# A change to a kernel

A Trainium2 kernel in raw Bass. Each change is traced through the code before it is run; then its result is given, and at the end why.

## The inputs

From the reference program:

~~~python
D_MODEL = 2048
BATCH = 1
SEQ = 256
DEPTH = 1
N_MIXERS = 2
HEAD_DIM = 128
GDN_QK_HEADS = D_MODEL // HEAD_DIM
GDN_V_HEADS = 2 * GDN_QK_HEADS
GDN_CONV = 4
GDN_CHUNK = 64
GDN_DQK = GDN_QK_HEADS * HEAD_DIM
GDN_DV = GDN_V_HEADS * HEAD_DIM
GDN_CONV_CH = 2 * GDN_DQK + GDN_DV
GDN_IN = GDN_CONV_CH + GDN_DV + 2 * GDN_V_HEADS
NSA_Q_HEADS = D_MODEL // HEAD_DIM
NSA_KV_HEADS = NSA_Q_HEADS // 4
NSA_GROUP = NSA_Q_HEADS // NSA_KV_HEADS
N_BRANCH = 3
CMP_LEN = 32
CMP_STRIDE = 16
SLC_LEN = 64
SLC_TOP = 16
WINDOW = 512
NSA_QBLOCK = 64
NSA_DQ = NSA_Q_HEADS * HEAD_DIM
NSA_DKV = NSA_KV_HEADS * HEAD_DIM
NSA_IN = NSA_DQ + 6 * NSA_DKV + NSA_Q_HEADS * N_BRANCH
_FF_RAW = -(-8 * D_MODEL // 3)
D_FF = -(-_FF_RAW // 256) * 256
ROPE_THETA = 10000.0
POS_OFFSET_MAX = 32768
LN_EPS = 1e-5
NORM_EPS = 1e-6
ALPHA_DN = (2 * DEPTH) ** 0.25
BETA_DN = (8 * DEPTH) ** -0.25
CHUNK = 64
CONV_WIDTH = D_MODEL
CONV_K = 3
SSM_WIDTH = D_MODEL // 2
SSM_GROUP = 16
SSM_STATE = 64
def setup_inputs(seed=0):
    out = dict(first_inputs(seed))
    for name, value in second_inputs(seed + 1).items():
        if name != "x":
            out[name + "_2"] = value
    return out
def setup_inputs(seed=0):
    import zlib
    import numpy as np
    out = dict(_drawn_inputs(seed))
    spreads = {}
    factors = {'mod_b': 4.884,
     'ln_b': 3.617,
     'gdn_norm_w': 3.353,
     'norm_g_2': 5.887,
     'a_re_2': 64.0,
     'a_im_2': 64.0,
     'log_dt_2': 64.0,
     'b_re_2': 64.0,
     'b_im_2': 64.0,
     'c_re_2': 64.0,
     'c_im_2': 64.0,
     'b_glu_2': 200.0,
     'final_g_2': 22.039,
     'd_skip_2': 4.817,
     'w_glu_2': 7.005,
     'w_out_b_2': 4.262}
    for name, (base, spread) in spreads.items():
        noise = np.random.default_rng([zlib.crc32(name.encode()), seed]).standard_normal(out[name].shape)
        drawn = base * np.exp(spread * noise) if base else spread * noise
        out[name] = __import__('jax').numpy.asarray(drawn.astype(out[name].dtype))
    for name, factor in factors.items():
        out[name] = (out[name] * factor).astype(out[name].dtype)
    return out
~~~

## The kernel

This version passes the check below. Parts that the changes do not touch are left out, as marked.

~~~python
import math
from contextlib import ExitStack
import concourse.bass as bass
import concourse.mybir as mybir
F32 = mybir.dt.float32
F32R = mybir.dt.float32r
ALU = mybir.AluOpType
ACT = mybir.ActivationFunctionType
P = 128
T = 256
TT = T // P
D = 2048
KD = D // P
NH = 32
NQK = 16
NIT = NQK // 2
VH = 4
GQ, GK, GV, GZ, GB, GA = 0, 2048, 4096, 8192, 12288, 12320
FF = 5632
KF = FF // P
PAIRS = 32
ALPHA = 2.0 ** 0.25
LN_EPS = 1e-5
EPS = 1e-6
LEVELS = (2, 4, 8, 16, 32)
BIG = -1.0e30
V_MODB, V_C, V_FG = 0, 96, 112
V_LNG, V_LNB, V_NG, V_CW2 = 128, 160, 192, 208
V_CW = 256
V_NW, V_BGLU, V_DSK = 512, 513, 521
V_ROWS = (128, 128, 128, 128, 17)
def order(*names):
    return {n: i + 1 for i, n in enumerate(names)}
PEO = order("ssq", "rows", "gram", "ktok", "vt1", *[f"{a}{s}" for s in LEVELS for a in ("x", "tx")],
            "u32", "x64", "ux64", "v0", "md0", "s", "o0", "r", "qs", "v1", "o1", "md1")
VO = order("qn", "qkn", "dt", "lt", "lm", "at", "us1", "tc",
           *[f"{a}{s}" for s in LEVELS for a in (("x", "t", "us") if s < 32 else ("x", "t"))],
           "x64", "u64", "md0", "o0", "rhs1", "o1", "oz", "md1", "on", "og")
AO = order("rnq", "rn", "exp", "kg", "vtok", "u1", "z", *[f"u{s}" for s in LEVELS], "v0", "s", "qs", "v1", "qkv", "rstd")
GO = order("rowm")
LN_QSCALE = -0.5 * math.log(128.0)
N_VEC = 12
NCH = 24
N_GDN = NCH * (NIT + 1)
RING = 3
PAUSE = (3, 4, 23)
PIECES = ((0, 2), (2, 4), (4, 8), (8, 12), (12, 16))
FIRST_PAUSE = (1, 4, 23)
LATE = NIT * 8 + 24
LATE_AT = {12: 3, 13: 4, 14: 5, 15: 6, 16: 7}
CK_FF = 40
CK_FB = CK_FF + 16
CK_FD = CK_FB + 24 * (KF // 4 - 1)
CK_HYB = CK_FD + 8
CK_MIX = CK_HYB + 32
CK_GA = CK_MIX + 128
CK_GLU = CK_GA + 8
CK_TAIL = CK_GLU + 8
CK_LAST = CK_TAIL + 3 * 28
CK_O = CK_LAST + 20
CK_END = CK_O + 32
AHEAD = 3
LAST_DOWN = ((0, 0), (0, 1), (1, 0), (1, 1), (0, 2), (1, 2), (0, 3), (1, 3))
W_GDN = 128 * (NIT + 1)
def out_chunk(t):
    if t < 8:
        return t // 2 % 2, 12 + 2 * (t // 4) + t % 2, t in (5, 7)
    return 2 + (t - 8) // 16, (t - 8) % 16, (t - 8) % 16 == 15
FIRST = [(g, 2 * c + i) for c in range(4) for g in range(3) for i in range(2)]
def chunk_of(g, n):
    return FIRST[n] if isinstance(g, int) and g == 0 else (n // 8, n % 8)
def gdn_bytes(g, n):
    return sum(32 if chunk_of(g, m)[0] == 0 else 16 for m in range(n % 4, n + 1, 4))
C_V, C_BG, C_CG, C_ZA, C_U, C_ZB, C_GA, C_GB = 0, 2048, 4096, 6144, 8192, 9216, 10240, 12288
MAGIC = 12582912.0
LN2_HI = 0.693359375
LN2_LO = math.log(2.0) - LN2_HI
TURN = (6.28125, 0.0019350051879882812, 2 * math.pi - 6.28125 - 0.0019350051879882812)
AO0 = 1
# ... lines 80 to 87 stand in the diff
        return [("mod", t) for t in range(a, b)]
    def chunk(n):
        return [("chunk", n)]
    def cols(s):
        return [("cols", s)]
    return [
        chunk(0) + mods(9, 11) + chunk(1) + mods(11, 12) + chunk(2) + cols(2) + chunk(3) + mods(12, 16)
        + chunk(4) + cols(3) + chunk(5) + mods(16, 18),
        chunk(6) + mods(18, 19) + chunk(7) + mods(19, 20) + chunk(8) + cols(4) + chunk(9) + mods(20, 24)
        + chunk(10) + cols(5) + chunk(11) + mods(24, 26),
        chunk(12) + mods(26, 28) + chunk(13) + cols(6) + chunk(14) + mods(28, 29) + chunk(15) + mods(29, 32) + cols(7)
        + chunk(16) + chunk(17),
        [("chunk", n) for n in range(18, NCH)],
    ]
def loads_order():
    def beside(first, until, *at):
        return [x for t in range(first, until) for x in [("mod", t)] + [("chunk", n) for n, m in at if m == t]]
    return [
        [("chunk", 0)] + beside(9, 18, (1, 9), (2, 10), (3, 11), (4, 14), (5, 15)),
        [("chunk", 6)] + beside(18, 26, (7, 18), (8, 19), (9, 19), (10, 22), (11, 23)),
        [("chunk", 12)] + beside(26, 32, (13, 26), (14, 27), (15, 28), (16, 31), (17, 31)),
        [("chunk", n) for n in range(18, NCH)],
    ]
OPENING = opening_order()
LOADS = loads_order()
def build(nc, A, out):
    ctx = ExitStack()
    with ctx:
        def sb(name, shape, dt=F32):
            return ctx.enter_context(nc.sbuf_tensor(name, shape, dt))
        def sem(name):
            return ctx.enter_context(nc.semaphore(name))
        ident = sb("ident", [P, P])
        ones = sb("ones", [P, P])
        mneg = sb("mneg", [P, P])
        m1t = sb("m1t", [P, P])
        masks = sb("masks", [P, 6, P])
        msk = {s: masks[:, i, :] for i, s in enumerate(LEVELS)}
        vc = sb("vc", [P, 640])
        cwv = vc[:, V_CW:V_CW + 256].rearrange("p (a t) -> p a t", a=4)
        identc = masks[:, 5, 0:64]
        pick4 = masks[:, 5, 64:64 + NH]
        modt = sb("modt", [P, 96])
        cst = sb("cst", [P, 4])
        sc1p = sb("sc1p", [P, KD])
        condt = sb("condt", [P, KD])
        x_at = nc.sbuf_base
        xT = sb("xT", [P, KD, T])
        h_at = nc.sbuf_base
        sb("hT", [P, KD, T])
        wr_at = nc.sbuf_base
        wr = sb("wr", [P, 10, 1024])
        ARENA = 31900
        arena_at = nc.sbuf_base
        arena = sb("arena", [P, ARENA])
        at = [0]
        def take(*shape):
            n = 1
            for s in shape:
                n *= s
            v = arena[:, at[0]:at[0] + n]
            at[0] += n
            assert at[0] <= ARENA, at
            names = "abcd"[:len(shape)]
            return v.rearrange(f"p ({' '.join(names)}) -> p {' '.join(names)}",
                               **{k: s for k, s in zip(names[:-1], shape[:-1])}) if len(shape) > 1 else v
        oT = take(NH, T)
        xtok = oT[:, 0:16, :].rearrange("p a b -> p (a b)").rearrange("p (t n) -> p t n", t=TT)
        vstage = oT[:, 16:19, :].rearrange("p a b -> p (a b)")[:, 0:640].rearrange("p (t n) -> p t n", t=5)
        mw = [take(4, 512) for _ in range(2)]
        acc = take(2, 512)
        mod_at = [at[0] + 2048 * i for i in range(3)]
        late_at = at[0]
        pend = take(8, T)
        zpend = take(VH, T)
        qk = take(4, T)
        vT = take(VH, T)
        zt = take(8, P)
        Xb = take(8, P)
        tb_at = at[0]
# ... lines 168 to 180 left out
        vtok = take(8, P)
# ... lines 182 to 355 left out
        s_pe = sem("s_pe")
        s_v = sem("s_v")
        s_a = sem("s_a")
# ... lines 359 to 363 left out
        s_vv, s_aa, s_gg = sem("s_vv"), sem("s_aa"), sem("s_gg")
# ... lines 365 to 439 left out
            def link(ins):
                n[0] += 1
                ins.then_inc(own, 1)
                eng.wait_ge(own, n[0])
# ... lines 444 to 459 left out
        def _(sp):
# ... lines 461 to 465 left out
            def gdn_load(g, c):
                sp.wait_ge(s_low, g * NCH + (c + 1))
                grp, kp = chunk_of(g, c)
                dst, k = wraw[c % 4], slice(2 * kp, 2 * kp + 2)
                if grp == 0:
                    sp.dma_start(dst[:, :, 0:256], w_in[:, k, bass.ds(g * 256 + GQ, 256)]).then_inc(s_w[c % 4], 16)
                    sp.dma_start(dst[:, :, 256:512], w_in[:, k, bass.ds(g * 256 + GK, 256)]).then_inc(s_w[c % 4], 16)
                else:
                    sp.dma_start(dst, w_in[:, k, bass.ds(g * 512 + (GV if grp == 1 else GZ), 512)]).then_inc(s_w[c % 4], 16)
# ... lines 475 to 484 left out
            with sp.Fori(0, NIT - 1) as j:
                for c in range(NCH):
                    gdn_load(j + 1, c)
            for c in range(NCH):
                sp.wait_ge(s_low, NIT * NCH + (c + 1))
# ... lines 490 to 495 left out
            def load(j, per, c, src):
# ... lines 497 to 499 left out
                sp.dma_start(wraw[c % 4], src).then_inc(s_w[c % 4], 16)
            def loads(j, per, c, w, first, n, cols=0):
                for t in range(n):
                    src = w[:, 2 * t:2 * t + 2, first:]
                    load(j, per, c + t, src[:, :, bass.ds(cols, 512)])
# ... lines 505 to 508 left out
            for half in range(2):
                for g in range(2):
                    loads(0, 0, 4 * half + 2 * g, w_out[:, 24 + 4 * half:28 + 4 * half, :], 512 * g, 2)
# ... lines 512 to 543 left out
            for i, (t, half) in enumerate(((0, 0), (0, 1), (1, 1))):
                sp.wait_ge(s_fin, i + 1)
                cols = slice(1024 * half, 1024 * half + 1024)
# ... lines 547 to 549 left out
        def _(pool):
            link, restart = chain(pool, s_gg)
            def mod_load(base, t):
                pool.wait_ge(s_acc, base + (t - 1))
                k = t % 4
                pool.dma_start(mw[t % 2], mod_w[:, 4 * k:4 * k + 4, bass.ds(base * 128 + (t // 4) * 512, 512)])\
                    .then_inc(s_mw[t % 2], 16)
            def late_load(i):
                k = 2 * i
                pool.dma_start(late[i], mod_w[:, k:k + 2, LATE * 128 + 512:LATE * 128 + 1024]).then_inc(s_lw[i], 16)
# ... lines 560 to 564 left out
            nc.gpsimd.affine_select(out=ident[:], in_=ident[:], compare_op=ALU.not_equal, fill=1.0, base=0,
# ... lines 566 to 574 left out
            nc.gpsimd.affine_select(out=mneg[:], in_=mneg[:], compare_op=ALU.is_ge, fill=BIG, base=0,
                                    pattern=[[1, P]], channel_multiplier=-1).then_inc(s_cst, 1)
            for s, m in [(1, m1t)] + list(msk.items()):
                link(nc.gpsimd.memset(m[:], 0.0))
                nb = P // (2 * s)
                half = m[:].rearrange("p (b two s) -> p b two s", two=2, s=s)
                v = half[:, :, 1, :] if s == 1 else half[:, :, 0, :]
                lo, hi = (0, 0) if s == 1 else (s, 2 * s - 1)
                link(nc.gpsimd.memset(v, 1.0))
                link(nc.gpsimd.affine_select(out=v, in_=v, compare_op=ALU.is_ge, fill=0.0, base=-lo,
                                             pattern=[[-2 * s, nb], [0, s]], channel_multiplier=1))
                nc.gpsimd.affine_select(out=v, in_=v, compare_op=ALU.is_ge, fill=0.0, base=hi,
                                        pattern=[[2 * s, nb], [0, s]], channel_multiplier=-1).then_inc(s_cst, 1)
            def batch(it, last=False):
# ... lines 589 to 592 left out
                for t in range(1, 22):
# ... lines 594 to 596 left out
                    if last:
                        if t in (7, 11):
                            mod_load(LATE, 2 + (t - 7) // 4)
                        if t in (12, 14, 16):
                            if t == 12:
                                pool.wait_ge(s_a, (NIT - 1) * len(AO) + AO0 + AO["u2"])
# ... lines 603 to 619 left out
            with pool.Fori(0, NIT - 1) as j:
                batch(j)
            batch(NIT - 1, True)
            restart()
            pool.wait_ge(s_v, NIT * len(VO))
# ... lines 625 to 662 left out
            def row_load(dst, src, sem):
                pool.dma_start(dst, src.unsqueeze(0).broadcast_to([P, D])).then_inc(sem, 16)
# ... lines 665 to 726 left out
        def _(pe):
            def tr(dst, src):
                n = src.shape[0]
                return nc.tensor.transpose(dst, src, ident[0:n, 0:n])
# ... lines 731 to 751 left out
            for t, n in enumerate(V_ROWS):
                dst = pd[0][:, 512 + t * P:512 + t * P + n] if t < 4 else pd[1][:, 512:512 + n]
                m = tr(dst, vstage[0:n, t, :])
# ... lines 755 to 812 left out
            def ochunk(c):
                if c == 12:
                    pe.wait_ge(s_cd, NIT * 2)
                pe.wait_ge(s_low, NIT * NCH + (c + 5))
# ... lines 817 to 819 left out
                for h in range(TT):
                    if c == 0:
                        pe.wait_ge(s_zo, 2 * NIT - 1 + h)
# ... lines 823 to 859 left out
            def delta(it):
                bp, bv, ba, bg = it * len(PEO), it * len(VO), it * len(AO), it * len(GO)
                def V(name): pe.wait_ge(s_v, bv + VO[name])
                def Ac(name): pe.wait_ge(s_a, ba + AO0 + AO[name])
# ... lines 864 to 899 left out
                def block(bank, half, i):
                    col = 512 * (i // 4) + 64 * (i % 4)
                    return bank[64 * half:64 * half + 64, col:col + 64]
# ... lines 903 to 930 left out
                for s in LEVELS:
                    V(f"x{s}")
                    Ac(f"u{s // 2}")
                    if s == 2:
                        Ac("vtok")
                    for b, n in each_block():
                        half, i = crossed(b, n)
                        r = slice(64 * half, 64 * half + 64)
# ... lines 939 to 968 left out
                for h in range(VH):
                    m = nc.tensor.matmul(pd[0][:, h * P:(h + 1) * P], Ub[:, h, :], vtok[:, h, :], start=True, stop=True)
# ... lines 971 to 1004 left out
                m.then_inc(s_pe, 1 if it < NIT - 1 else 2)
                if it < NIT - 1:
# ... lines 1007 to 1025 left out
            for j in range(1, NIT - 1):
                steps = beside(delta(j), steps, lambda c: gchunk(j + 1, c))
            steps = beside(delta(NIT - 1), steps, ochunk)
# ... lines 1029 to 1082 left out
            for t in range(CK_FF - 1):
# ... lines 1084 to 1096 left out
                if t == 2:
                    pe.wait_ge(s_v, NIT * len(VO))
# ... lines 1099 to 1118 left out
                if t == 22:
                    pe.wait_ge(s_acc, LATE + 8)
# ... lines 1121 to 1132 left out
            def flip(n, p, src, bank):
                pe.wait_ge(s_xn, 5 * n + p + 1)
                for k in range(*PIECES[p]):
                    for h in range(TT):
                        m = tr(bank[:, k % 4 * T + h * P:k % 4 * T + (h + 1) * P], src[:, h, k * P:(k + 1) * P])
# ... lines 1138 to 1145 left out
            def normed(n, t, src, bank):
                if t == 2:
                    pe.wait_ge(s_ap, 9)
                    flip(n, 3, src, bank)
                if t == 4:
                    pe.wait_ge(s_hx, 5 * n + 2)
                    flip(n, 4, src, pd[0])
# ... lines 1153 to 1235 left out
            def flip_tokens(src):
                for k in range(4):
                    for h in range(TT):
                        m = tr(pg[1][:, k * T + h * P:k * T + (h + 1) * P], halves(fl(src))[:, h, k * P:(k + 1) * P])
# ... lines 1240 to 1316 left out
        def _(act):
# ... lines 1318 to 1320 left out
            with nc.allow_non_contiguous_dma("small vectors"):
                rows = []
                def vrow(col, src):
                    n = src.shape[0]
                    tile, r = col // P, col % P
                    assert r + n <= P
                    rows.append((vstage[r:r + n, tile, :], src))
# ... lines 1328 to 1342 left out
                for dst, src in rows:
                    act.dma_start(dst, src).then_inc(s_vec, 16)
# ... lines 1345 to 1407 left out
            def z_out(g, half):
                first_g = isinstance(g, int) and g == 0
                if half == 0 and not first_g:
# ... lines 1411 to 1413 left out
                cut = slice(512 * half, 512 * half + 512)
# ... lines 1415 to 1419 left out
            def silu_v(g):
                act.wait_ge(s_cd, g * 2 + 2)
                a(vT.rearrange("p a b -> p (a b)"), pend[:, 4:8, :].rearrange("p a b -> p (a b)"), ACT.Silu).then_inc(s_a, 1)
            def silu_z(g):
                act.wait_ge(s_zo, 2 * g + 2)
                a(zt.rearrange("p a b -> p (a b)"), zpend.rearrange("p a b -> p (a b)"), ACT.Silu).then_inc(s_a, 1)
            def delta(it, more):
# ... lines 1427 to 1437 left out
                a(pd[0][:, 0:512], pd[0][:, 0:512], ACT.Exp, scale=-0.5, bias=cst[:, 2:3]).then_inc(s_a, 1)
                a(pd[0][:, 512:1024], pd[0][:, 512:1024], ACT.Exp, scale=-0.5).then_inc(s_a, 1)
# ... lines 1440 to 1445 left out
                a(dTb.rearrange("p a b -> p (a b)"), dTb.rearrange("p a b -> p (a b)"), ACT.Exp).then_inc(s_a, 1)
# ... lines 1447 to 1450 left out
                a(vtok[:, 0:VH, :].rearrange("p a b -> p (a b)"), pd[0][:, 512:1024], ACT.Copy).then_inc(s_a, 1)
                yield
                PEw("vt1")
                a(vtok[:, VH:8, :].rearrange("p (a b) t -> p a (b t)", a=2),
                  pd[0][:].rearrange("p (a c) -> p a c", a=2)[:, :, 256:512], ACT.Copy).then_inc(s_a, 1)
                def cross(s):
                    V(f"us{s}")
                    a(Uc[0:64, 0:4, :], heads(Us)[64:P, :, 0, :], ACT.Copy)
                    a(Uc[64:P, 0:4, :], heads(Us)[0:64, :, 1, :], ACT.Copy).then_inc(s_a, 1)
# ... lines 1460 to 1463 left out
                for s in LEVELS:
                    if s < 32:
                        cross(s)
                    else:
# ... lines 1468 to 1471 left out
                        a(Uc[0:64, 0:4, :], pd[0][0:64, 512:768].rearrange("p (n t) -> p n t", t=64), ACT.Copy)\
                            .then_inc(s_a, 1)
# ... lines 1474 to 1477 left out
                m.then_inc(s_a, 1)
                yield
                PEw("s")
                a(Sb.rearrange("p a b -> p (a b)"), pd[1][:, 0:512], ACT.Copy).then_inc(s_a, 1)
# ... lines 1482 to 1485 left out
                m.then_inc(s_a, 1)
# ... lines 1487 to 1492 left out
                m.then_inc(s_a, 1)
# ... lines 1494 to 1496 left out
                else:
                    act.wait_ge(s_a, it * len(AO) + AO0 + AO["v1"])
                    act.sem_inc(s_a, 1)
# ... lines 1500 to 1509 left out
                a(rstd, rstd, ACT.Exp, scale=-0.5).then_inc(s_a, 1)
# ... lines 1511 to 1531 left out
            def beside(j, taps=True):
                steps = delta(j, taps)
                for t in range(1, 24):
# ... lines 1535 to 1547 left out
                    if isinstance(j, int) and j == NIT - 2 and t in OUT_EARLY:
# ... lines 1549 to 1572 left out
            with act.Fori(0, NIT - 2) as j:
                beside(j)
                turn(j)
            beside(NIT - 2)
            turn(NIT - 2)
            beside(NIT - 1, False)
            act.wait_ge(s_pk, N_GDN + 3)
            high(0, 0, 2)
            act.wait_ge(s_v, (NIT - 1) * len(VO) + VO["og"])
# ... lines 1582 to 1689 left out
            def gelu():
                act.wait_ge(s_yt, 10)
                a(fl(yb), fl(yb), ACT.Gelu_apprx_tanh).then_inc(s_gel, 1)
            def out_ga(j, per, c):
                used(j, per, c)
                if not isinstance(j, int):
                    act.wait_ge(s_m, j + 2)
                a(fl(gat), pg[0][:], ACT.Sigmoid).then_inc(s_gate, 1)
            def out_gb(j, per, c, n):
                used(j, per, c)
                act.wait_ge(s_ms, n + 1)
                a(fl(gbt), pd[1][:], ACT.Sigmoid).then_inc(s_gb, 1)
            def out_glu(i):
                used(0, 0, CK_GLU + 4 * i + 3)
                for n in range(4):
                    k = 4 * i + n
                    m = a(glu[:, k, :], (pd[1], pg[1])[i][:, n * T:(n + 1) * T], ACT.Sigmoid,
                          bias=vc[:, V_BGLU + k:V_BGLU + k + 1])
                m.then_inc(s_glu, 1)
            def ya_high(c):
                act.wait_ge(s_yg, 2)
                a(fl(ya_s[0][:, 4 * c:4 * c + 4, :]), fl(yaT[:, 4 * c:4 * c + 4, :]), ACT.Copy).then_inc(s_yah, 1)
            stream(0, 0, CK_GA, 8, {0: gelu, 7: lambda: out_ga(0, 0, CK_GA + 7)})
            stream(0, 0, CK_GLU, 8, {3: lambda: out_glu(0), 7: lambda: out_glu(1)})
            stream(0, 0, CK_TAIL, 28, {**{t: (lambda t=t: ya_high(t)) for t in range(4)},
                                       7: lambda: out_gb(0, 0, CK_TAIL + 7, 0),
                                       27: lambda: (act.wait_ge(s_m, 2), out_ga(0, 0, CK_TAIL + 27))})
            with act.Fori(1, 3) as j:
                stream(j, 28, CK_TAIL, 28, {7: lambda: out_gb(j, 28, CK_TAIL + 7, j),
                                            27: lambda: out_ga(j, 28, CK_TAIL + 27)})
            stream(0, 0, CK_LAST, 20, {7: lambda: out_gb(0, 0, CK_LAST + 7, 3)})
            nc.scalar.preload_act_table_set("natural_log_exp_and_others")
            def squares_o(g):
                act.wait_ge(s_x3, g + 1)
                for t in range(TT):
                    link(a(sqo, res[:, t, 512 * g:512 * (g + 1)], ACT.Square, accum_out=ssq2[:, t, g:g + 1]))
                act.sem_inc(s_sq, 1)
                for t in range(TT):
                    link(a(ssq1[:, t:t + 1], ssq2[:, t, g:g + 1], ACT.Identity, scale=1.0 / D,
                           bias=ssq1[:, t:t + 1] if g else cst[:, 0:1]))
            def inverse_o(t):
                act.wait_ge(s_x3, 4 + t)
                link(a(sqo, res[:, t, 1536:2048], ACT.Square, accum_out=ssq2[:, t, 3:4]))
                link(a(rs[:, t:t + 1], ssq2[:, t, 3:4], ACT.Ln, scale=1.0 / D, bias=ssq1[:, t:t + 1]))
                a(rs[:, t:t + 1], rs[:, t:t + 1], ACT.Exp, scale=-0.5).then_inc(s_rs, 1)
            restart()
            stream(0, 0, CK_O, 32, {8 * g + 12: (lambda g=g: squares_o(g)) for g in range(3)})
            for t in range(TT):
                inverse_o(t)
            act.wait_ge(s_rs, 8)
            act.wait_ge(s_fg, 3)
            a(res[:, 1, 0:1024], res[:, 1, 0:1024], ACT.Copy, scale=rs[:, 1:2]).then_inc(s_fa, 1)
            act.wait_ge(s_fa, 1)
            act.dma_start(out[0, P:T, 0:1024], res[:, 1, 0:1024]).then_inc(s_out, 16)
        @block.vector
        def _(dve):
            v = nc.vector
            link, restart = chain(dve, s_vv)
            stt = v.scalar_tensor_tensor
            def mod_column(s):
                dve.wait_ge(s_cs, s + 1)
                i = 4 * MOD_SEQ[s]
                v.tensor_tensor(modt[:, i:i + 4], pd[0][:, 0:4], vc[:, V_MODB + i:V_MODB + i + 4], ALU.add)\
                    .then_inc(s_mc, 1)
            def hidden_first(c):
                dve.wait_ge(s_mc, 2 * c + 2)
                v.tensor_scalar(sc1p[:, 4 * c:4 * c + 4], modt[:, KD + 4 * c:KD + 4 * c + 4], 1.0, None, ALU.add)\
                    .then_inc(s_mt, 1)
                dve.wait_ge(s_mt, c + 1)
                if c == 0:
                    dve.wait_ge(s_a0, A0["x3"])
                for k in range(4 * c, 4 * c + 4):
                    m = v.tensor_scalar(xT[:, k, :], xT[:, k, :], sc1p[:, k:k + 1], modt[:, k:k + 1], ALU.mult, ALU.add)
                m.then_inc(s_h1, 1)
            def hidden_low(c):
                dve.wait_ge(s_h2, c + 1)
                x4, h4, l4 = (b[:, 4 * c:4 * c + 4, :].rearrange("p a b -> p (a b)") for b in (xT, h_s[0], h_s[1]))
                v.tensor_tensor(l4, x4, h4.bitcast(F32), ALU.subtract).then_inc(s_h3, 1)
            def first_low(n):
                dve.wait_ge(s_hi, n + 1)
# ... lines 1770 to 1787 stand in the diff
                    m.then_inc(s_acc, 1)
                    dve.wait_ge(s_acc, base + t + 1)
            def late_half(i):
                dve.wait_ge(s_lw[i], 16)
                for k in range(2):
                    kk = 2 * i + k
                    if kk == 0:
                        m = v.tensor_scalar(late_acc, late[i][:, k, :], condt[:, kk:kk + 1], None, ALU.mult)
                    else:
                        m = stt(out=late_acc, in0=late[i][:, k, :], scalar=condt[:, kk:kk + 1], in1=late_acc,
                                op0=ALU.mult, op1=ALU.add)
                    if kk < 15:
                        link(m)
                    else:
                        m.then_inc(s_acc, 4)
            def gate_weights():
                dve.wait_ge(s_wb1, 1)
                for w in range(2):
                    m = v.tensor_tensor(gate_cols(wb[1][:], w), gate_cols(wba, 1 - w), gate_cols(wb[0][:].bitcast(F32), w),
                                        ALU.subtract)
                m.then_inc(s_wb2, 1)
            dve.sem_inc(s_low, 4)
            dve.sem_inc(s_acc, 32)
            dve.wait_ge(s_cst, 1)
            v.tensor_reduce(sel, ident[:].rearrange("p (a b) -> p a b", b=32)[:, :, 0], mybir.AxisListType.X, ALU.add)\
                .then_inc(s_sel, 1)
            restart()
            dve.wait_ge(s_a0, A0["vec"])
            link(v.tensor_copy(cwc[:, :, 0:2], cwv[:, :, 0:2]))
            link(v.tensor_copy(cwc[:, :, 2:4], cwv[:, :, 16:18]))
            v.tensor_copy(cwc[:, :, 4:8], cwv[:, :, 32:36]).then_inc(s_v0, 1)
            mod_column(0)
            gate_weights()
            dve.wait_ge(s_cst, N_CST)
            v.tensor_copy(m1t[64:P, 0:64], m1t[64:P, 64:P])
            v.tensor_copy(identc[0:64], ident[0:64, 0:64])
            v.tensor_copy(identc[64:P], ident[64:P, 64:P])
            for n in range(4):
                v.tensor_copy(pick4[NH * n:NH * (n + 1)], ident[NH * n:NH * (n + 1), NH * n:NH * (n + 1)])
            link(v.tensor_copy(masks[64:P, 0:5, 0:64], masks[64:P, 0:5, 64:P]))
            mod_column(1)
            for c in range(4):
                hidden_first(c)
                first_low(6 * c)
                hidden_low(c)
                first_low(6 * c + 1)
                first_low(6 * c + 2)
                if c < 3:
                    first_low(6 * c + 3)
                    mod_column(2 * c + 2)
                    first_low(6 * c + 4)
                    first_low(6 * c + 5)
                    mod_column(2 * c + 3)
            dve.wait_ge(s_cst, N_CST)
            def conv(g, grp):
                for sh in range(1, 4):
                    if sh == 1:
                        dve.wait_ge(s_cv, g * 8 + 4 * grp + 4)
                    for n in range(4):
                        tile = grp * 4 + n
                        m = stt(out=pend[:, tile, sh:T], in0=pg[grp][:, n * T:(n + 1) * T - sh],
                                scalar=cwc[:, 3 - sh, tile:tile + 1], in1=pend[:, tile, sh:T],
                                op0=ALU.mult, op1=ALU.add)
                    if sh < 3:
                        link(m)
                    else:
                        m.then_inc(s_cd, 1)
                    yield
            def squares(it):
                dve.wait_ge(s_qk, it + 1)
                fq = qk.rearrange("p a b -> p (a b)")
                v.tensor_tensor(sqb, fq, fq, ALU.mult).then_inc(s_sq1, 1)
            v.memset(Ub[64:P, :, 0:64], 0.0)
            gxv = lambda r: gx[0:NH, r, :]
            link(v.memset(gxv(0), 1.0))
            dve.wait_ge(s_a0, A0["sp"])
            link(stt(out=gxv(1), in0=aT[0:NH], scalar=0.0, in1=bT[0:NH], op0=ALU.max, op1=ALU.add))
            link(v.tensor_scalar(gxv(1), gxv(1), alog[0:NH, 2:3], -1.0, ALU.mult, ALU.mult))
            for c in range(TT):
                link(v.tensor_tensor_scan(gx[0:NH, 3, c * P:(c + 1) * P], gx[0:NH, 0, c * P:(c + 1) * P],
# ... lines 1868 to 1886 left out
            def delta(it, mods):
                bp, ba, bv = it * len(PEO), it * len(AO), it * len(VO)
                def PEw(name): dve.wait_ge(s_pe, bp + PEO[name])
                def Ac(name): dve.wait_ge(s_a, ba + AO0 + AO[name])
# ... lines 1891 to 1913 left out
                for b in range(2):
                    r = slice(64 * b, 64 * b + 64)
                    m = v.tensor_tensor(Us[r], lTb[r, :, r], m1t[r, 0:64].unsqueeze(1).broadcast_to([64, 8, 64]),
                                        ALU.mult)
                done(m)
                for b in range(4):
                    m = v.tensor_tensor(aTb[:, 2 * b:2 * b + 2, :],
                                        pd[1][:, 512 + b * P:512 + (b + 1) * P].unsqueeze(1).broadcast_to([P, 2, P]),
                                        dTb[:, 2 * b:2 * b + 2, :], ALU.mult)
                done(m)
                yield
                dve.wait_ge(s_v, bv + VO["lm"])
                done(v.tensor_tensor(Us, identc.unsqueeze(1).broadcast_to([P, 8, 64]), Us, ALU.subtract))
                dve.wait_ge(s_v, bv + VO["us1"])
                done(v.transpose(Tc, Us))
                yield
                for s in LEVELS:
                    PEw(f"x{s}")
                    done(v.tensor_tensor(four(Xc), compact(pd[1]),
                                         msk[s][:, 0:64].unsqueeze(1).unsqueeze(1).broadcast_to([P, 2, 4, 64]), ALU.mult))
                    yield
                    PEw(f"tx{s}")
                    done(v.tensor_tensor(heads(Tc), heads(Tc), by_n(compact(pd[1])), ALU.subtract))
                    if s < 32:
                        dve.wait_ge(s_v, bv + VO[f"t{s}"])
                        done(v.transpose(Us, Tc))
                    yield
                PEw("x64")
                done(v.tensor_copy(Xc[:, 0:4, :].rearrange("p a b -> p (a b)"), pd[1][:, 0:256]))
                yield
                PEw("ux64")
                done(v.tensor_scalar(heads(Ub[0:64, :, 64:P]), by_n(compact(pd[1])[0:64]), -1.0, None, ALU.mult))
                yield
                PEw("md0")
                mod_sum(it, 0)
                PEw("o0")
                done(v.tensor_copy(ob[:, 0:VH, :].rearrange("p a b -> p (a b)"), pd[1][:, 512:1024]))
                yield
                PEw("r")
                for h in range(VH):
                    m = stt(out=rhs1[:, h, :], in0=pd[0][:, h * P:(h + 1) * P], scalar=tkc[:, 5, h:h + 1],
                            in1=vtok[:, VH + h, :], op0=ALU.mult, op1=ALU.add)
                done(m)
                yield
                if not mods:
                    low(0, 0, 0)
                PEw("o1")
                Ac("qs")
                done(v.tensor_tensor(ob[:, VH:8, :].rearrange("p a b -> p (a b)"),
                                     ob[:, VH:8, :].rearrange("p a b -> p (a b)"), pd[0][:, 0:512], ALU.add))
                dve.wait_ge(s_v, bv + VO["o1"])
                Ac("z")
                done(v.tensor_tensor(oz, ob, zt, ALU.mult))
                if mods:
                    squares(it + 1)
                if mods:
                    PEw("md1")
                    mod_sum(it, 1)
                else:
                    low(0, 0, 1)
                    dve.wait_ge(s_v, bv + VO["oz"])
                    dve.sem_inc(s_v, 1)
                dve.wait_ge(s_v, bv + VO["oz"])
                Ac("rstd")
                done(v.tensor_tensor(oz, oz, rstd.unsqueeze(2).broadcast_to([P, 8, P]), ALU.mult))
                yield
            def mod_sum(it, i):
                v.tensor_reduce(modt[:, bass.ds(it * 8 + 32 + 4 * i, 4)],
                                pd[0][:, 512:1024].rearrange("p (q t) -> p q t", t=P), mybir.AxisListType.X,
                                ALU.add).then_inc(s_v, 1)
            def finish(it):
                dve.wait_ge(s_ot, it + 1)
                v.tensor_scalar(oT[:, bass.ds(it * VH, VH), :].rearrange("p h (c t) -> p c h t", c=TT),
                                pd[1][:].rearrange("p (c h t) -> p c h t", c=TT, h=VH), vc[:, V_NW:V_NW + 1], None,
                                ALU.mult).then_inc(s_v, 1)
            def o_low(i):
                dve.wait_ge(s_oh, i + 1)
                k = slice(4 * i, 4 * i + 4)
                v.tensor_tensor(fl(o_s[1][:, k, :]), fl(oT[:, k, :]), fl(o_s[0][:, k, :]).bitcast(F32),
                                ALU.subtract).then_inc(s_os, 1)
# ... lines 1994 to 2001 stand in the diff
                for t in range(18):
                    next(steps, None)
                    if t == 5:
                        first = conv(j + 1, 0)
                    if 5 <= t < 8:
                        next(first)
                    if t == 13:
                        second = conv(j + 1, 1)
                    if 13 <= t < 16:
                        next(second)
                    mods(j, t)
                    if isinstance(j, int) and t == 16:
                        o_low(0)
                        o_low(1)
            with dve.Fori(0, NIT - 2) as j:
                iteration(j)
                finish(j)
            iteration(NIT - 2)
            finish(NIT - 2)
            def low(j, per, c):
                dve.wait_ge(s_hc, j * per + (c + 1))
                v.tensor_tensor(wl[c % 4][:], wraw[c % 4], wh[c % 4][:].bitcast(F32), ALU.subtract).then_inc(s_lc, 1)
            def stream(j, per, c, n, events={}):
                for t in range(n):
                    if not (isinstance(j, int) and c + t + AHEAD >= CK_END):
                        low(j, per, c + t + AHEAD)
                    if t in events:
                        events[t]()
            def used(j, per, c):
                dve.wait_ge(s_ck, j * per + (c + 5))
            dve.sem_inc(s_lc, 4)
            steps = delta(NIT - 1, False)
            for t in range(18):
                next(steps, None)
                if t in LATE_LOWS:
# ... lines 2037 to 2043 stand in the diff
            dve.wait_ge(s_v, (NIT - 1) * len(VO) + VO["md0"])
            link(v.tensor_tensor(modt[:, 32:92], modt[:, 32:92], vc[:, V_MODB + 32:V_MODB + 92], ALU.add))
            finish(NIT - 1)
            low(0, 0, 2)
            o_low(7)
            def factors():
                restart()
                lng, lnb = vc[:, V_LNG:V_LNG + KD], vc[:, V_LNB:V_LNB + KD]
                link(v.tensor_scalar(sc2p, modt[:, 4 * KD:5 * KD], 1.0, None, ALU.add))
                link(v.tensor_tensor(g1, lng, sc2p, ALU.mult))
                link(v.tensor_tensor(b1, lnb, sc2p, ALU.mult))
                link(v.tensor_tensor(b1, b1, modt[:, 3 * KD:4 * KD], ALU.add))
                ng = vc[:, V_NG:V_NG + KD]
                v.tensor_tensor(g2n, vc[:, V_LNG + KD:V_LNG + 2 * KD], ng, ALU.mult)
                link(v.tensor_tensor(b2n, vc[:, V_LNB + KD:V_LNB + 2 * KD], ng, ALU.mult))
                restart()
            def wide(row, g):
                return row[:, 512 * g:512 * (g + 1)].unsqueeze(1).broadcast_to([P, TT, 512])
            def scaled(g, bank, row):
                link(v.tensor_tensor(halves(bank), halves(bank), wide(row, g), ALU.mult))
            def stats(g):
                for t in range(TT):
                    link(v.bn_stats(bst[:, t, g, :], res[:, t, 512 * g:512 * (g + 1)]))
            def stats_last(t):
                link(v.bn_stats(bst[:, t, 3, :], res[:, t, 1536:2048]))
                v.bn_aggr(mv[:, t, :], bst[:, t].rearrange("p a b -> p (a b)")).then_inc(s_mv, 1)
            def normalise(dst, p):
                k0, k1 = PIECES[p]
                cut = slice(P * k0, P * k1)
                for t in range(TT):
                    m = v.tensor_scalar(dst[:, t, cut], res[:, t, cut], mv[:, t, 0:1], rs[:, t:t + 1], ALU.subtract,
                                        ALU.mult)
                m.then_inc(s_xn, 1)
            def parts(dst, k, src):
                link(v.tensor_copy(fl(dst[0][:, k, :]), fl(src)))
                return v.tensor_tensor(fl(dst[1][:, k, :]), fl(src), fl(dst[0][:, k, :]).bitcast(F32), ALU.subtract)
            def split_up(n, p, tmp, k0, k1):
                dve.wait_ge(s_hx, 5 * n + p + 1)
                c = k0 // 4
                parts(h_s, slice(k0, k1), tmp[c % len(tmp)][:, k0 - 4 * c:k1 - 4 * c, :]).then_inc(s_hn, (k1 - k0) // 2)
            ts, tt = v.tensor_scalar, v.tensor_tensor
            are, aim, ldt, dt, xr, th, r, phi, sn, sh, tA, tB, tC, tD, cs, den = (prm[:, i, :] for i in range(16))
            tint = prm[:, 16, :].bitcast(mybir.dt.int32)
            def mul(o, x, y): link(tt(o, x, y, ALU.mult))
            def log_steps():
                dve.wait_ge(s_raw, 48)
                v.tensor_copy(araw[0:PAIRS, 2, :].rearrange("p (g q) -> p g q", g=2),
                              ldraw[0:PAIRS, :].unsqueeze(2).broadcast_to([PAIRS, 2, 64])).then_inc(s_vx, 1)
            def exp(o, x):
                yield link(ts(tA, x, -104.0, 89.0, ALU.max, ALU.min))
                yield link(ts(tB, tA, 1.0 / math.log(2.0), MAGIC, ALU.mult, ALU.add))
                yield link(ts(tB, tB, MAGIC, None, ALU.subtract))
                yield link(stt(out=tA, in0=tB, scalar=-LN2_HI, in1=tA, op0=ALU.mult, op1=ALU.add))
                yield link(stt(out=tA, in0=tB, scalar=-LN2_LO, in1=tA, op0=ALU.mult, op1=ALU.add))
                yield link(ts(tC, tA, 1.0 / math.factorial(8), None, ALU.mult))
                for n in range(7, 0, -1):
                    yield link(stt(out=tC, in0=tC, scalar=1.0 / math.factorial(n), in1=tA, op0=ALU.add, op1=ALU.mult))
                yield link(ts(tB, tB, 127.0, 0.0, ALU.add, ALU.max))
                yield link(ts(tint, tB, 8388608.0, None, ALU.mult))
                yield link(stt(out=o, in0=tC, scalar=1.0, in1=prm[:, 16, :], op0=ALU.add, op1=ALU.mult))
            def angles():
                dve.wait_ge(s_ap, 2)
                yield from exp(dt, ldt)
                yield mul(xr, are, dt)
                yield mul(th, aim, dt)
                yield from exp(rdec, xr)
                yield link(ts(tB, th, 1.0 / (2 * math.pi), MAGIC, ALU.mult, ALU.add))
                yield link(ts(tB, tB, MAGIC, None, ALU.subtract))
                yield link(stt(out=th, in0=tB, scalar=-TURN[0], in1=th, op0=ALU.mult, op1=ALU.add))
                yield link(stt(out=th, in0=tB, scalar=-TURN[1], in1=th, op0=ALU.mult, op1=ALU.add))
                yield link(stt(out=th, in0=tB, scalar=-TURN[2], in1=th, op0=ALU.mult, op1=ALU.add))
                ts(phi, th, 3.1415925, -3.1415925, ALU.min, ALU.max).then_inc(s_vx, 1)
            def inputs():
                dve.wait_ge(s_ap, 5)
                dve.wait_ge(s_braw, 64)
                yield link(stt(out=tD, in0=sh, scalar=-2.0, in1=sh, op0=ALU.mult, op1=ALU.mult))
                yield link(ts(cs, tD, 1.0, None, ALU.add))
                yield link(stt(out=tA, in0=rdec, scalar=-1.0, in1=cs, op0=ALU.add, op1=ALU.mult))
                yield link(tt(tA, tA, tD, ALU.add))
                yield mul(tB, rdec, sn)
# ... lines 2124 to 2214 left out
            def hidden_parts(it, bank=pd[0], dst=hg_s):
                restart()
                dve.wait_ge(s_ht, it + 1)
                link(v.tensor_copy(fl(dst[0][:, 0:4, :]), bank[:]))
                v.tensor_tensor(fl(dst[1][:, 0:4, :]), bank[:], fl(dst[0][:, 0:4, :]).bitcast(F32), ALU.subtract)\
# ... lines 2220 to 2487 left out
~~~

## The check

Each version is built for the chip and then run in the instruction-level simulator with its race detector on. The run must end, and the outputs must be finite and agree with the reference within bounds. A version can fail by a data race, a semaphore race, a deadlock, NaN or inf, wrong values, a read of memory that it has not written, or a refusal by the build. The simulator fills memory that was never written with NaN and refuses most reads of bytes that still belong to an earlier tile. The race detector takes semaphore waits and drains, with what follows from them, as order. Queue order serves between TensorE's matmuls and transposes, except in the row-tile case below; on another engine it does not order a compute instruction's write after an earlier compute instruction's read, whatever the distance. It also counts as data races, when nothing orders them, two engines on one PSUM bank and 32-partition quadrant, reads included; two matmuls from different row tiles of one tiling mode into one bank and quadrant; and two Pool instructions in which different Q7 cores both read or both write the same 16 partitions, the cores being counted from each operand's start partition. A wait on an engine's compute instruction covers its earlier compute instructions. Most reads of SBUF or PSUM bytes last written under another tensor's name are refused, padding included.

## Change 1, to the kernel above

~~~diff
--- before.py
+++ after.py
@@ -80,8 +80,9 @@
 N_CST = 1 + 4 + 1 + 1 + 6
 A0 = {"cond": 1, "vec": 3, "x0": 4, "x3": 7, "sp": 9, "eb": 10, "decay": 12, "tok": 15}
 V0 = {"cw": 1, "gc": 2, "gparts": 3, "beta": 4}
+MOD_HALVES = {0: (0, 1), **{t: (t - 1,) for t in range(3, 11)}, 11: (10, 11), 14: (12,), 15: (13,), 16: (14, 15)}
 LATE_LOWS = (0, 1, 2, 4, 6)
-LATE_HALVES = (0, 3, 5, 7, 9, 11, 12, 13)
+LATE_HALVES = (0, 3, 5, 7, 9, 11, 12, 14)
 MOD_SEQ = [c + 4 * i for c in range(4) for i in range(2)]
 def opening_order():
     def mods(a, b):
@@ -1770,18 +1771,23 @@
                 v.tensor_tensor(wl[n % RING][:], wraw[n % 4], wh[n % RING][:].bitcast(F32), ALU.subtract)\
                     .then_inc(s_low, 1)
             spare = pd[0][:, 512:1024]
-            def mod_half(base, t, half, held=()):
+            def mod_half(base, t, half, held=range(0)):
                 if half == 0:
                     dve.wait_ge(s_mw[t % 2], base * 8 + (16 * (t // 2 + 1) - 8 * 32))
                 for k in range(2 * half, 2 * half + 2):
                     kk = (t % 4) * 4 + k
                     kept = acc[:, (t // 4) % 2, :]
-                    src, dst = (spare if kk in held else kept), (spare if kk + 1 in held else kept)
-                    if kk == 0:
+                    aside = kk in held
+                    ends = aside and kk == held[-1]
+                    src, dst = (spare if aside else kept), (spare if aside and not (ends and held[0] == 0) else kept)
+                    if kk == 0 or aside and kk == held[0]:
                         m = v.tensor_scalar(dst, mw[t % 2][:, k, :], condt[:, kk:kk + 1], None, ALU.mult)
                     else:
                         m = stt(out=dst, in0=mw[t % 2][:, k, :], scalar=condt[:, kk:kk + 1], in1=src,
                                 op0=ALU.mult, op1=ALU.add)
+                    if ends and held[0] > 0:
+                        link(m)
+                        m = v.tensor_tensor(kept, kept, spare, ALU.add)
                     if k < 3:
                         link(m)
                 if half == 1:
@@ -1994,8 +2000,8 @@
             def mods(it, t):
                 if t == 3:
                     dve.wait_ge(s_a, it * len(AO) + AO0 + AO["vtok"])
-                for half in (0, 1) if t == 0 else (t - 1,) if 3 <= t < 17 else ():
-                    held = range(5, 16) if 2 <= half < 8 else range(1, 6) if 8 <= half < 11 else ()
+                for half in MOD_HALVES.get(t, ()):
+                    held = range(4, 16) if 2 <= half < 8 else range(8) if 8 <= half < 12 else range(0)
                     mod_half(it * 8 + 32, half // 2, half % 2, held)
             def iteration(j):
                 steps = delta(j, True)
@@ -2037,7 +2043,9 @@
                     o_low(2 + LATE_LOWS.index(t))
                 if t in LATE_HALVES:
                     n = LATE_HALVES.index(t)
-                    mod_half(LATE, n // 2, n % 2)
+                    if n == 1:
+                        dve.wait_ge(s_a, (NIT - 1) * len(AO) + AO0 + AO["vtok"])
+                    mod_half(LATE, n // 2, n % 2, range(2, 12) if 1 <= n < 6 else range(0))
                 if t == 16:
                     for i in range(3):
                         late_half(i)
~~~

### Trace

1. Hunks in diff order.
 - Constants: `MOD_HALVES` maps DVE step t to mod halves. `LATE_HALVES` moves its last entry from 13 to 14.
 - `mod_half`: touches `acc` (SBUF), `spare = pd[0][:, 512:1024]` (one PSUM bank), `mw`, `condt`, `s_vv` through `link`, and `s_acc`. A held run now starts its own sum in `spare` and is then either added to `kept` or written out to it.
 - `mods`: uses the table; held is `range(4, 16)` for halves 2..7 and `range(8)` for halves 8..11.
 - Last iteration: halves 1..5 use `spare` with `range(2, 12)`, and a `vtok` wait is added at n == 1.

2. Does the table cover each half once and in order? It gives t=0: 0,1; t=3..10: 2..9; t=11: 10,11; t=14: 12; t=15: 13; t=16: 14,15. That is all 16 halves, ascending. Each odd half adds 1 to `s_acc`, giving 8 per iteration as before. The late table has eight entries for n=0..7. Counts hold.

3. Arithmetic of halves 0..7.
 - kk=0 is a `tensor_scalar` into kept, and kk=1..3 accumulate in kept.
 - kk=4 is in held and equals `held[0]`, so `tensor_scalar` writes spare without reading it.
 - kk=5..14 go spare to spare.
 - At kk=15, `ends` is true and `held[0]` is 4, so the `stt` writes spare. Then come `link(m)` and `tensor_tensor(kept, kept, spare, ALU.add)`.
 - Here k is 3, so the add carries `then_inc(s_acc, 1)`, and the DVE waits for it. The sum is complete before the increment.

4. Halves 8..15. kk=0 writes spare and kk=1..6 stay there. At kk=7, `ends` holds with `held[0] == 0`, so source is spare and destination is kept (group 1); no add follows. From half 12 held is `range(0)`, and kk=8..15 use kept. Could `held[-1]` on the empty range raise? It is evaluated only after `aside`, which is false. Both short-circuits are safe.

5. Late halves. kk=0,1 go into kept at t=0. kk=2 starts spare at n=1. kk=11 is n=5, k=3: spare, link, add, `s_acc`. kk=12..15 use kept. Result: 0..1 + 2..11 + 12..15, each term once.

6. Same-engine order. Every spare-to-spare pair has k<3 (linked) or k=3 (`s_acc` increment plus wait). Is the new add ordered after the last kept write? kk=3 in the loop closes with the `s_acc` wait; kk=1 in the late case is linked. The added `link` raises both the increment count and the wait value through `n[0] += 1`. The chain's restart line is left out, but the new link sits in the same traced body.

7. Operand legality. The add has one PSUM input (spare) and one SBUF input (kept), fp32, 512 wide, within one bank. The PSUM skill page allows VectorE at most one tensor input from PSUM, and this has exactly one. In `stt`, mw is SBUF and spare is PSUM. Nothing to refuse.

8. When is the spare bank free in the loop? ACT's last early read of `pd[0][768:1024]` is the second vtok copy, and the DVE waits `AO["vtok"]` at t=3 before half 2. First use is the same half as before. The next foreign user is PE "u32", whose result ACT reads from `pd[0][0:64, 512:768]`.
 The printed delta has 17 yields against 18 `next` calls. With one yield in the left-out head, t=3 is x2, t=11 is x32 and t=12 is t32. Earlier code touched spare until half 10 at t=11; now it does so until half 11, also at t=11. No DVE increment on `s_v` lies between halves 10 and 11. A u32 that waits for t32 is therefore behind both. The PE line itself is left out.

9. Last iteration: the same question, since spare was not used there. First use is n=1 at t=3, behind the new vtok wait. Last use is the add of n=5 at t=11, before t32 at t=12. PE runs the same `delta(it)`, so the same guard serves. The printed `ochunk` waits on `s_zo`, the token of the pg-side work; its destination lines are left out. In the last iteration PE's md0 comes much later.

10. Can the new vtok wait block for ever? By then t=3's `next(steps)` has passed `PEw("x2")`, and vt1 precedes x2 in `PEO`, so the PE input of vtok is done. PE asks `Ac("vtok")` for s == 2, ahead of tx2, and the DVE would wait for tx2 at t=4 anyway. `o_low` runs at t=2 and t=4 but not t=3, so only half 1 moves behind the wait. Half 1 frees `mod_load(LATE, 2)` at Pool t=7, which is later work. No cycle appears.

11. Late half 7 at t=14 gives `s_acc` LATE+4, which md0 needs. The DVE's t=14 step waits for ux64, ahead of md0 in `PEO`, and `PEw("md0")` is at t=15. So half 7 comes before the DVE blocks on md0.

12. Of the loop halves moved later, half 13 goes from t=14 to t=15, which is behind the DVE's wait for md0 and o0. Who needs `s_acc` base+7? `mod_load(next base, 0)` waits base' - 1. If Pool met that load before work PE needs for o0, a cycle would form. The place of loads 0 and 1 is left out. In the last batch only loads 2 and 3 are printed inside the step loop, at 7 and 11, which fits 0 and 1 standing at the head of a batch. Load 1 needs half 15, still at t=16. Load 7 needs half 11, now earlier (t=11). Half 12 waits for load 6, which needs half 9 at t=10. Printed lines show no cycle.

13. md0 in the loop needs base+4 (half 7, t=8, unchanged); md1 needs base+8 (t=16, before t=17). `acc` group 0 is next rewritten at the following t=0, as earlier.

14. Weighing: the sums are regrouped in fp32 and stay complete. The riskiest new access is the last iteration's `spare` use, closed by the added `AO["vtok"]` wait at the front and by t32 following n=5 at the back. The remaining doubt is half 13's delay against Pool's unseen load positions. The forecast is that the version passes.

Verdict before the run: it passes the check (chance of passing: 84 in 100).

### Result

The version passed the check. It also gave the right result on a Trainium2 chip.

## Why change 1 passed

A near version failed with a data race:

~~~text
PsumBankConflict: PSUM bank conflict (core 0): DVE WRITE(pd0) and the earlier Activation READ(pd0) both use PSUM bank 5, partitions 0-31, and nothing orders them: the earlier instruction is Activation instruction #717 and engine DVE is only synchronized with Activation instructions through #713.
Prior Instruction I-16794 : ACT Activation wait:S[s_pe]>=194 out=[dt.float32@arena_set+26112:[[31900, 128], [1, 512]]] in=[dt.float32@pd0_set+256:[[1024, 128], [512, 2], [1, 256]], 0, 1, 0] func=ActivationFunctionType.Copy  update:S[s_a]++1
[cut]
~~~

From that version to this one:

~~~diff
--- before.py
+++ after.py
@@ -2044,4 +2044,6 @@
                 if t in LATE_HALVES:
                     n = LATE_HALVES.index(t)
+                    if n == 1:
+                        dve.wait_ge(s_a, (NIT - 1) * len(AO) + AO0 + AO["vtok"])
                     mod_half(LATE, n // 2, n % 2, range(2, 12) if 1 <= n < 6 else range(0))
                 if t == 16:
~~~

The easiest break is the last iteration. Before the change its halves called `mod_half(LATE, n // 2, n % 2)` with nothing held, so all went to `acc`. Now halves n = 1 to 5 get `range(2, 12)`, and kk = 2 opens a sum by writing `spare = pd[0][:, 512:1024]` at t = 3.

ACT's second vtok copy reads `pd[0]` columns 256-511 and 768-1023. At t = 3 the DVE has waited for "x2", which comes after "vt1" in `PEO`, but that shows only that PE filled the bank, not that ACT read it. PE's `Ac("vtok")` stands ahead of "tx2", which the DVE awaits only at t = 4.

The added wait on `(NIT - 1) * len(AO) + AO0 + AO["vtok"]` closes this. The near version lacks just that line. Its message names the copy: offset 256 with `[512, 2], [1, 256]`, waiting for 194 = 7 * 27 + 5, "vt1" of the last iteration. ACT's #717 was unordered, the DVE being synchronized only through #713. The DVE write is likely kk = 2 of n = 1. In the loop, `if t == 3` in `mods` gives the same guard.

The rule on one bank and 32-partition quadrant comes from the check and the message. The Trainium skill's PSUM page gives it too, as a hardware error.

The sums stay whole: each held run starts with `tensor_scalar` and ends in `kept`.

The trace in hindsight. Step 9, with step 10 for deadlock, decided it: it placed first use of `spare` at n = 1, t = 3, behind the new wait, and last use at n = 5, t = 11. Steps 3 to 5 account for every kk once. Step 8 rested on an assumed yield in the left-out head and on PE's unseen "u32" line; step 9 on where `ochunk` writes; step 12 on the unseen place of Pool loads 0 and 1; step 13 on PE's unseen waits for the sums. The pass settles for this version that no deadlock or bank conflict was met there. The near version's message confirms the vtok hazard that step 9 closed.

To carry over. When a partial sum is moved into a PSUM bank in a peeled last iteration, check that the writing engine has waited for the other engine's last read of that bank there too; a wait for the PE that filled the bank does not cover that read.
